# Combining expert outputs: a 0/1 selection matmul over gate-scaled rows split into high and low float32r parts, with the buffers re-laid for it

A Trainium2 kernel in raw Bass, reviewed for correctness before it was run.

## The reference

~~~python
import math
import jax
import jax.numpy as jnp
from jax import lax
import numpy as np
D_MODEL = 1024
BATCH = 1
SEQ = 256
DEPTH = 2
N_Q_HEADS = 8
N_KV_HEADS = 2
HEAD_DIM = 64
ATT_WIDTH = N_Q_HEADS * HEAD_DIM
KV_WIDTH = N_KV_HEADS * HEAD_DIM
WINDOW = 128
BLOCK = 128
ROT_DIM = HEAD_DIM // 4
ROPE_THETA = 500000.0
CONV_WIDTH = D_MODEL - ATT_WIDTH
CONV_GROUPS = 8
CONV_K = 3
MIX_WIDTH = ATT_WIDTH + CONV_WIDTH
Q_END = ATT_WIDTH
K_END = Q_END + KV_WIDTH
V_END = K_END + KV_WIDTH
B_END = V_END + CONV_WIDTH
C_END = B_END + CONV_WIDTH
IN_WIDTH = C_END + CONV_WIDTH
D_FF_DENSE = 2816
N_EXPERTS = 8
TOP_K = 2
D_FF_EXPERT = 3584
N_DENSE = (DEPTH + 1) // 2
N_MOE = DEPTH // 2
EPS = 1e-5
NEG_INF = -1e30
kernel_name = "hybrid_swa_shortconv_moe_encoder"
def rmsnorm(x, g):
    xf = x.astype(jnp.float32)
    y = xf * lax.rsqrt(jnp.mean(xf * xf, axis=-1, keepdims=True) + EPS)
    return (y * g.astype(jnp.float32)).astype(x.dtype)
def rope_tables(positions):
    inv_freq = ROPE_THETA ** (-jnp.arange(0, ROT_DIM, 2, dtype=jnp.float32) / ROT_DIM)
    ang = positions.astype(jnp.float32)[..., None] * inv_freq
    return jnp.cos(ang)[:, :, None, :], jnp.sin(ang)[:, :, None, :]
def partial_rope(t, cos, sin):
    tf = t.astype(jnp.float32)
    x1 = tf[..., : ROT_DIM // 2]
    x2 = tf[..., ROT_DIM // 2: ROT_DIM]
    rot = jnp.concatenate([x1 * cos - x2 * sin, x2 * cos + x1 * sin], axis=-1)
    return jnp.concatenate([rot, tf[..., ROT_DIM:]], axis=-1).astype(t.dtype)
def window_attention(q, k, v, sink):
    b, s = q.shape[0], q.shape[1]
    nb = s // BLOCK
    g = N_Q_HEADS // N_KV_HEADS
    qb = q.reshape(b, nb, BLOCK, N_KV_HEADS, g, HEAD_DIM)
    def band(t):
        tp = jnp.pad(t, ((0, 0), (BLOCK, BLOCK), (0, 0), (0, 0)))
        tp = tp.reshape(b, nb + 2, BLOCK, N_KV_HEADS, HEAD_DIM)
        return jnp.concatenate([tp[:, :-2], tp[:, 1:-1], tp[:, 2:]], axis=2)
    kb, vb = band(k), band(v)
    scores = jnp.einsum('bnqkgd,bnskd->bnkgqs', qb, kb).astype(jnp.float32) * (HEAD_DIM ** -0.5)
    blk = jnp.arange(nb)[:, None, None] * BLOCK
    qpos = blk + jnp.arange(BLOCK)[None, :, None]
    kpos = blk - BLOCK + jnp.arange(3 * BLOCK)[None, None, :]
    valid = (jnp.abs(qpos - kpos) <= WINDOW) & (kpos >= 0) & (kpos < s)
    scores = jnp.where(valid[None, :, None, None], scores, NEG_INF)
    sink_b = sink.astype(jnp.float32).reshape(1, 1, N_KV_HEADS, g, 1, 1)
    m = jnp.maximum(jnp.max(scores, axis=-1, keepdims=True), sink_b)
    p = jnp.exp(scores - m)
    denom = jnp.sum(p, axis=-1, keepdims=True) + jnp.exp(sink_b - m)
    probs = (p / denom).astype(v.dtype)
    out = jnp.einsum('bnkgqs,bnskd->bnqkgd', probs, vb)
    return out.reshape(b, s, ATT_WIDTH)
def short_conv(bg, cg, u, w):
    z = cg * u
    zp = jnp.pad(z, ((0, 0), (1, 1), (0, 0)))
    conv = zp[:, :-2] * w[0] + zp[:, 1:-1] * w[1] + zp[:, 2:] * w[2]
    return bg * conv
def mixer(h, cos, sin, w_in, conv_w, sink, att_out_g, conv_out_g, w_out):
    b, s, _ = h.shape
    proj = h @ w_in
    q = proj[..., :Q_END].reshape(b, s, N_Q_HEADS, HEAD_DIM)
    k = proj[..., Q_END:K_END].reshape(b, s, N_KV_HEADS, HEAD_DIM)
    v = proj[..., K_END:V_END].reshape(b, s, N_KV_HEADS, HEAD_DIM)
    bg = proj[..., V_END:B_END]
    cg = proj[..., B_END:C_END]
    u = proj[..., C_END:]
    q = partial_rope(q, cos, sin)
    k = partial_rope(k, cos, sin)
    y_att = rmsnorm(window_attention(q, k, v, sink), att_out_g)
    y_conv = rmsnorm(short_conv(bg, cg, u, conv_w), conv_out_g)
    return jnp.concatenate([y_att, y_conv], axis=-1) @ w_out
def swiglu(t, w_gate, w_up, w_down):
    return (jax.nn.silu(t @ w_gate) * (t @ w_up)) @ w_down
def moe_swiglu(h, w_router, w_gate, w_up, w_down):
    b, s, d = h.shape
    t = h.reshape(b * s, d)
    logits = (t @ w_router).astype(jnp.float32)
    top_val, top_idx = lax.top_k(logits, TOP_K)
    gates = jax.nn.softmax(top_val, axis=-1)
    combine = jnp.sum(jax.nn.one_hot(top_idx, N_EXPERTS, dtype=jnp.float32) * gates[..., None], axis=1)
    out = jnp.zeros_like(t)
    for e in range(N_EXPERTS):
        out = out + combine[:, e:e + 1].astype(t.dtype) * swiglu(t, w_gate[e], w_up[e], w_down[e])
    return out.reshape(b, s, d)
def setup_inputs(seed: int = 0) -> dict:
    key = jax.random.key(seed)
    ks = jax.random.split(key, 20)
    f32 = jnp.float32
    def nrm(k, shape, fan_in):
        return jax.random.normal(k, shape, f32) * (fan_in ** -0.5)
    def gain(k, shape):
        return 1.0 + 0.05 * jax.random.normal(k, shape, f32)
    x = jax.random.normal(ks[0], (BATCH, SEQ, D_MODEL), f32)
    positions = jnp.broadcast_to(jnp.arange(SEQ, dtype=jnp.int32), (BATCH, SEQ))
    return {
        "x": x,
        "positions": positions,
        "mix_norm_g": gain(ks[1], (DEPTH, D_MODEL)),
        "w_in": nrm(ks[2], (DEPTH, D_MODEL, IN_WIDTH), D_MODEL),
        "conv_w": nrm(ks[3], (DEPTH, CONV_K, CONV_WIDTH), CONV_K),
        "sink": 0.5 * jax.random.normal(ks[4], (DEPTH, N_Q_HEADS), f32),
        "att_out_g": gain(ks[5], (DEPTH, ATT_WIDTH)),
        "conv_out_g": gain(ks[6], (DEPTH, CONV_WIDTH)),
        "w_out": nrm(ks[7], (DEPTH, MIX_WIDTH, D_MODEL), MIX_WIDTH),
        "ffn_norm_g": gain(ks[8], (DEPTH, D_MODEL)),
        "dense_w_gate": nrm(ks[9], (N_DENSE, D_MODEL, D_FF_DENSE), D_MODEL),
        "dense_w_up": nrm(ks[10], (N_DENSE, D_MODEL, D_FF_DENSE), D_MODEL),
        "dense_w_down": nrm(ks[11], (N_DENSE, D_FF_DENSE, D_MODEL), D_FF_DENSE),
        "router_w": nrm(ks[12], (N_MOE, D_MODEL, N_EXPERTS), D_MODEL),
        "moe_w_gate": nrm(ks[13], (N_MOE, N_EXPERTS, D_MODEL, D_FF_EXPERT), D_MODEL),
        "moe_w_up": nrm(ks[14], (N_MOE, N_EXPERTS, D_MODEL, D_FF_EXPERT), D_MODEL),
        "moe_w_down": nrm(ks[15], (N_MOE, N_EXPERTS, D_FF_EXPERT, D_MODEL), D_FF_EXPERT),
        "final_norm_g": gain(ks[16], (D_MODEL,)),
    }
def reference(x, positions, mix_norm_g, w_in, conv_w, sink, att_out_g, conv_out_g, w_out,
              ffn_norm_g, dense_w_gate, dense_w_up, dense_w_down, router_w,
              moe_w_gate, moe_w_up, moe_w_down, final_norm_g):
    cos, sin = rope_tables(positions)
    for layer in range(DEPTH):
        h = rmsnorm(x, mix_norm_g[layer])
        x = x + mixer(h, cos, sin, w_in[layer], conv_w[layer], sink[layer],
                      att_out_g[layer], conv_out_g[layer], w_out[layer])
        h = rmsnorm(x, ffn_norm_g[layer])
        j = layer // 2
        if layer % 2 == 0:
            x = x + swiglu(h, dense_w_gate[j], dense_w_up[j], dense_w_down[j])
        else:
            x = x + moe_swiglu(h, router_w[j], moe_w_gate[j], moe_w_up[j], moe_w_down[j])
    return rmsnorm(x, final_norm_g)
_drawn_inputs = setup_inputs
def setup_inputs(seed=0):
    import zlib
    import numpy as np
    out = dict(_drawn_inputs(seed))
    spreads = {}
    factors = {'sink': 6.027}
    for name, (base, spread) in spreads.items():
        noise = np.random.default_rng([zlib.crc32(name.encode()), seed]).standard_normal(out[name].shape)
        drawn = base * np.exp(spread * noise) if base else spread * noise
        out[name] = jnp.asarray(drawn.astype(out[name].dtype))
    for name, factor in factors.items():
        out[name] = (out[name] * factor).astype(out[name].dtype)
    return out
~~~

## The kernel before

This version passed the check below.

Parts that the change does not touch are left out, as marked.

~~~python
from contextlib import ExitStack
import numpy as np
import concourse.bass as bass
from concourse import mybir
ALU = mybir.AluOpType
ACT = mybir.ActivationFunctionType
AX = mybir.AxisListType.X
F32 = mybir.dt.float32
F32R = mybir.dt.float32r
I32 = mybir.dt.int32
U32 = mybir.dt.uint32
P = 128
D = 1024
KT = D // P
SEQ = 256
NT = SEQ // P
NH, NKV, HD = 8, 2, 64
AW = NH * HD
KVW = NKV * HD
CW = D - AW
CT = CW // P
QKV = AW + 2 * KVW
ROT = HD // 4
HR = ROT // 2
WINDOW = 128
THETA = 500000.0
EPS = 1e-5
NEG = -1e30
FD = 2816
NE = 8
FE = 3584
HALF = 256
BLK = 2 * HALF
RING = 6
PW = 1024
MIX_UNITS = [("q", 4, 0, 1), ("kv", 2, 1, 1), ("c", 4, 2, 1), ("u", 4, 3, 1), ("b", 4, 0, 1),
             ("out0", 4, 1, 2), ("out1", 4, 2, 2)]
OUT_ORDER = (2, 3, 0, 1)
MIX_FIRST = {}
MIX_PIECES = 0
# ... lines 41 to 47 left out
DH = FD // HALF
D_PIECES = 6 * DH
MIX_BASE = [0, MIX_PIECES + D_PIECES]
DENSE_BASE = MIX_PIECES
CAPS = (160, 128, 96, 96, 96, 64, 64, 32)
PAIRS = ((0, 7), (1, 6), (3, 4), (2, 5))
NP = len(PAIRS)
NB = 4
BN = FE // NB
DT = BN // P
UNITS = 2
KU = KT // UNITS
HALF_TILES = (4, DT - 4)
STEPS = [(p, w, b) for p in range(NP) for b in range(NB) for w in range(2)]
NS = len(STEPS)
PS = 2 * NB
UCOLS = KU * BN
SLOTS = 192
GT = SEQ // 64
WIDE = 128
SLOTS_FIRST = 7
SLOTS_AFTER = 9
WP = 4
# ... lines 71 to 81 left out
ROW_OF = {(0, 0, 0): (0, 0), (0, 0, 1): (0, 64), (0, 0, 2): (1, 32), (0, 1, 0): (1, 0),
# ... lines 83 to 87 left out
SUM_OF = {(0, 0, 0): (3, 0), (0, 0, 1): (4, 0), (0, 0, 2): (6, 0), (0, 1, 0): (6, 256),
# ... lines 89 to 114 left out
GROUPS = {(p, w): sorted((Group(p, w, i) for i in range(group_count(p, w))), key=lambda g: g.wide)
# ... lines 116 to 125 left out
def wide_groups(s):
    return [g for g in groups_of(s) if g.wide]
def tile_rows(p, tile):
    return max(g.row + g.n for w in range(2) for g in GROUPS[p, w] if g.tile == tile)
SUMS = [0]
WIDE_SUMS = [0]
SMALL_SUMS = [0]
EARLY_SUMS = [0]
# ... lines 134 to 146 left out
UNIT_ORDER = [x for _s in range(NS + 1) for x in unit_order(_s) if 0 <= x[1] < NS]
FIRST_UNIT = {}
FIRST_PIECE = {}
N_UNITS = 0
N_PIECES = 0
# ... lines 152 to 158 left out
UNIT_READ = [len(small_groups(_s)) > 0 for _what, _s in UNIT_ORDER for _ in range(UNITS)]
UNIT_LOADS = [2 if _what == "d" and wide(_s) else 1 for _what, _s in UNIT_ORDER for _ in range(UNITS)]
UNIT_LOADS[0] = 0
LAST_WIDE = max(FIRST_PIECE)
SLOT, BEFORE, LANDED = [], [], []
# ... lines 164 to 175 left out
PIECE_UNIT = {}
PIECE_USES = {}
# ... lines 178 to 207 left out
    return None
EXTRA = {}
for _p in range(NP):
    for _n in range(3 * PS):
        if extra_kind(_p, _n) is not None:
            EXTRA[_p, _n] = len(EXTRA) + 1
ANY_PARTS = ((slice(0, P), slice(0, P * HALF_TILES[1])), (slice(0, 64), slice(P * HALF_TILES[1], P * HALF_TILES[0])))
ANY_COLS = P * HALF_TILES[1] + 64
LAST_BANKS = (7, 0, 1, 5)
FIRST_BANKS = (3, 4, 6, 7)
CONSTS = 7
POOL_STEPS = 7 + NE + 5
def build_trunk(nc, x_d, pos_d, mix_g, w_in, conv_w, sink, att_g, conv_g, w_out, ffn_g, dg, du, dd,
                router, eg, eu, ed, final_g, out_d):
    ctx = ExitStack()
    with ctx:
        def sb(name, shape, dt=F32):
            return ctx.enter_context(nc.sbuf_tensor(name, shape, dt))
        front = ExitStack()
        def front_sb(name, shape, dt=F32):
            return front.enter_context(nc.sbuf_tensor(name, shape, dt))
        def sem(name):
            return ctx.enter_context(nc.semaphore(name))
        bank = [ctx.enter_context(nc.psum_tensor(f"bank{i}", [P, 512], F32)) for i in range(8)]
        x = sb("x", [P, NT, D])
        xn = sb("xn", [P, NT, D])
        gain_rows = sb("gain_rows", [P, D])
        zeros = sb("zeros", [P, 512], F32R)
        ident = sb("ident", [P, P])
        ones = sb("ones", [P, P])
        before = sb("before", [P, P])
        iota = sb("iota", [P, SEQ])
        limits = sb("limits", [P, NE])
# ... lines 241 to 303 left out
        with ExitStack() as one:
            at_hi.append(one.enter_context(nc.sbuf_tensor("at_hi1", [P, 512], F32R)))
            at_lo.append(one.enter_context(nc.sbuf_tensor("at_lo1", [P, 512], F32R)))
# ... lines 307 to 316 left out
        def sb_in(stack, name, shape, dt=F32):
            return stack.enter_context(nc.sbuf_tensor(name, shape, dt))
# ... lines 319 to 322 left out
        ring_after = sb("ring_after", [P, after_cols])
        with ExitStack() as one:
            wide_acts = [[sb_in(one, f"wide_{part}{p}", [P, KT, WIDE], F32R) for part in ("hi", "lo")]
                         for p in range(NP) if wide_pair(p)]
        with ExitStack() as one:
            all_acts = sb_in(one, "all_acts", [P, KT, SEQ])
        late_acts = [sb(f"late_acts{p}", [P, 2 * KT * WIDE]) for p in range(2, NP)]
        first_acts = [sb(f"first_acts{p}", [P, KT * 64]) for p in range(2)]
        with ExitStack() as one:
            g_silu = sb_in(one, "g_silu", [P, 512])
            g_gated = sb_in(one, "g_gated", [P, 512])
            g_at = [sb_in(one, f"g_at{g}", [P, 512]) for g in range(GT)]
        silu_buf = sb("silu_buf", [P, BN + BN // 4])
        at_buf = sb("at_buf", [P, 3 * (BN // 4)])
        with ExitStack() as one:
            at_wide_hi = sb_in(one, "at_wide_hi", [P, 2, 512], F32R)
            at_wide_lo = sb_in(one, "at_wide_lo", [P, 2, 512], F32R)
        at_late = sb("at_late", [P, 2048])
        yt = sb("yt", [P, 2, D])
        gselT = sb("gselT", [P, 2, SEQ])
        sel_buf = sb("sel_buf", [P, NT * SEQ])
        gsel = sb("gsel", [P, 2, NT, P])
        def flat(u):
            k = SLOT[u]
            if k < SLOTS_FIRST:
                return ring[:, k, :]
# ... lines 349 to 387 left out
        unit_in = [sem(f"unit_in{n}") for n in range(4)]
        down_in = [sem(f"down_in{n}") for n in range(2)]
        hi_done, lo_done, piece_used = sem("hi_done"), sem("lo_done"), sem("piece_used")
        x_in = [sem("x_in0"), sem("x_in1")]
        consts_in = sem("consts_in")
        gain_in = sem("gain_in")
        router_in = sem("router_in")
        stored = sem("stored")
        pool_done = sem("pool_done")
        dve_step, act_step = sem("dve_step"), sem("act_step")
        trig_arg = sem("trig_arg")
        trig_done = sem("trig_done")
        x_changed = sem("x_changed")
# ... lines 401 to 462 left out
        OUT_BANKS = ((2, 4), (6, 0))
        TURN_BANKS = (2, 7)
        CMS = 6
        ROUTE_X = (2, 3, 2, 3)
        LOGIT_T = (4, 5)
        LOGITS = (7, 0)
        KEY, RANKS, GAIN = 6, 1, 5
# ... lines 470 to 481 left out
        def _(sp):
# ... lines 483 to 573 left out
            for t in range(NT):
                for c in range(2):
                    half = slice(c * 512, (c + 1) * 512)
                    sp.wait_ge(final_done, 2 * t + c + 1)
                    sp.dma_start(out_d[0, t * P:(t + 1) * P, half], xn[:, t, half]).then_inc(stored, 16)
            sp.wait_ge(stored, 64)
        @block.gpsimd
        def _(pool):
# ... lines 582 to 586 left out
            link(nc.gpsimd.memset(ident[:, :], 0.0))
            pool.wait_ge(pool_done, n)
            nc.gpsimd.affine_select(out=ident[:, :], in_=ident[:, :], compare_op=ALU.not_equal, fill=1.0,
                                    base=0, pattern=[[-1, P]], channel_multiplier=1).then_inc(ident_done, 1)
            nc.gpsimd.dma_start(g_ffn[:, :, :], ffn_g.rearrange("l (p k) -> p l k", k=KT)).then_inc(consts_in, 16)
            nc.gpsimd.dma_start(g_att[:, :, :], att_g.rearrange("l (p k) -> p l k", k=4)).then_inc(consts_in, 16)
            nc.gpsimd.dma_start(g_conv[:, :, :], conv_g.rearrange("l (p k) -> p l k", k=CT)).then_inc(consts_in, 16)
            for layer in range(2):
                nc.gpsimd.dma_start(cw[:, layer], conv_w[layer].rearrange("w (p k) -> p w k", k=CT)).then_inc(consts_in, 16)
            nc.gpsimd.dma_start(sink_sb[:, :, :], sink.partition_broadcast(P)).then_inc(consts_in, 16)
            nc.gpsimd.dma_start(g_route[:, :], ffn_g[1].rearrange("(k p) -> k p", k=KT)).then_inc(consts_in, 16)
            link(nc.gpsimd.memset(rout[:, :, :], 0.0))
            link(nc.gpsimd.memset(ones[:, :], 1.0))
# ... lines 600 to 603 left out
            for e in range(NE):
                link(nc.gpsimd.memset(limits[:, e:e + 1], float(NE * (CAPS[e] + 1))))
            pool.wait_ge(pool_done, n)
            link(nc.gpsimd.affine_select(out=mask[:, 0, :], in_=mask[:, 0, :], compare_op=ALU.is_ge, fill=NEG,
                                         base=WINDOW, pattern=[[-1, SEQ]], channel_multiplier=1))
# ... lines 609 to 614 left out
            link(nc.gpsimd.iota(down_from[:, :], [[-1, NE]], base=NE - 1, channel_multiplier=0,
                                allow_small_or_imprecise_dtypes=True))
            assert n == POOL_STEPS
            nc.gpsimd.dma_start(rout[:, :, 0:NE], router[0].rearrange("(k p) e -> p k e", k=KT)).then_inc(router_in, 16)
            nc.gpsimd.dma_start(gain_rows[:, :], ffn_g[1].partition_broadcast(P)).then_inc(gain_in, 16)
            pool.wait_ge(gain_in, 16)
            pool.wait_ge(xg_done, 4)
            nc.gpsimd.dma_start(gain_rows[:, :], final_g.partition_broadcast(P)).then_inc(gain_in, 16)
        @block.scalar
        def _(act):
            def copy(out, in_, **kw):
                return nc.scalar.activation(out, in_, ACT.Copy, **kw)
            def split_hi(n, src, ring, width=PW):
                if not isinstance(n, int) or n >= RING:
# ... lines 629 to 632 left out
                elif len(src.shape) == 4:
                    out = out.rearrange("p (k g c) -> p k g c", k=src.shape[1], g=src.shape[2])
                copy(out, src).then_inc(hi_done, 1)
            def mix_pieces(layer, a, b):
                for name, pieces, buf, _ in MIX_UNITS:
# ... lines 638 to 667 left out
            def norm_hi(n, gain, banks):
# ... lines 669 to 672 left out
                for b in range(4):
                    act.wait_ge(xT_done, 4 * n + b + 1)
                    for k in (2 * b, 2 * b + 1):
                        copy(act_hi[:, k, :], bank[banks[b]][:, (k % 2) * 256:(k % 2) * 256 + 256],
                             scale=gain[:, k:k + 1]).then_inc(xThi_done, 1)
                    if n == 0 and b == 0:
                        mix_pieces(0, 0, 1)
# ... lines 680 to 685 left out
            def probT_copy(layer, t):
                act.wait_ge(probT_done, 2 * layer + t + 1)
                for b in range(2):
                    copy(probT[:, b * 512:(b + 1) * 512], bank[b][:, :]).then_inc(probT_out_a, 1)
            def mixer(layer):
                base = MIX_BASE[layer]
# ... lines 692 to 705 left out
                for t in range(NT):
                    copy(qkv[:, t, 0:AW].rearrange("p (c g d) -> p g c d", g=NKV, d=HD),
                         bank[4 + t][:, :].rearrange("p (g c d) -> p g c d", g=NKV, d=HD),
                         scale=rstd[:, t:t + 1]).then_inc(qkv_out, 1)
                pieces(10, 12)
                if layer == 0:
# ... lines 712 to 714 left out
                for t in range(NT):
                    copy(qkv[:, t, AW:QKV], bank[6 + t][:, 0:256], scale=rstd[:, t:t + 1]).then_inc(qkv_out, 1)
                pieces(12, 14)
                used(9)
                for t in range(NT):
                    copy(z[:, t, :], bank[4 + t][:, :], scale=rstd[:, t:t + 1]).then_inc(c_out, 1)
                act.wait_ge(qkT_done, layer + 1)
                for b in range(2):
# ... lines 723 to 759 left out
                nc.scalar.activation(std_c[:, :], bank[CMS][:, 0:NT], ACT.Sqrt, bias=eps[:, 0:1],
                                     scale=1.0 / CW).then_inc(cstd_done, 1)
                pieces(24, 26)
            def gu_src(s, half, q):
# ... lines 764 to 770 left out
            def dense():
# ... lines 772 to 785 left out
                def turned(h, half):
                    act.wait_ge(gT_done, h + 1)
                    copy(at_hi[half][:, :], bank[TURN_BANKS[half]][:, :]).then_inc(atTh_done, 1)
                gu_pieces_hi(b0, b0, 0, 0, 2, 4)
                norm_stats(1, 4)
# ... lines 791 to 823 left out
            def experts_by_size():
                def turned_out(s, j):
                    n = P * HALF_TILES[j]
                    act.wait_ge(turn_done, wide_turned(s, j))
                    copy(at_wide_hi[:, j, 0:n], bank[2][:, 0:n]).then_inc(at_done, 1)
                def hi_pieces(what, u, q0=0, q1=4):
                    i = (u - FIRST_UNIT[what, 0]) % UNITS
                    if q0 == 0 and u > 0:
                        act.wait_ge(ring_in[SLOT[u]], LANDED[u])
                    for q in range(q0, q1):
# ... lines 834 to 840 left out
                        a, b = piece_cols(what, i, q)
                        copy(w_hi[:, n % WP, 0:b - a], flat(u)[:, a:b]).then_inc(w_hi_done, 1)
                def silu_of(s, i):
                    g = groups_of(s)[i]
# ... lines 845 to 852 left out
                    if i == 0 and s > 0:
                        act.wait_ge(small_at_done, SMALL_SUMS[s])
                    out, gate = e_silu(s, g)[:, 0:n], bank[g.gate][:, 0:n]
                    if not g.wide:
                        out, gate = out.rearrange("p (t j) -> p t j", j=32), turn_order(s, gate)
                    nc.scalar.activation(out, gate, ACT.Silu).then_inc(e_silu_done, 1)
                m = pair_slots(0)
                for c in range(4):
                    act.wait_ge(first_gather, c + 1)
                    got = bank[FIRST_BANKS[c]][:, 0:2 * m].rearrange("p (k n) -> p k n", k=2)
                    copy(wide_acts[0][0][:, 2 * c:2 * c + 2, :], got[:, :, 0:WIDE])
                    copy(acts[0][:, 2 * c:2 * c + 2, :], got[:, :, WIDE:m]).then_inc(first_plain, 1)
                    if c < 2:
                        hi_pieces("g", 0, c, c + 1)
                for s in range(NS + 1):
                    turns = len(wide_groups(s - 1)) if s > 0 else 0
                    if s < NS and wide(s):
                        hi_pieces("g", FIRST_UNIT["g", s], 0 if s > 0 else 2)
                        hi_pieces("g", FIRST_UNIT["g", s] + 1)
                        for i in range(len(small_groups(s))):
                            silu_of(s, i)
                        hi_pieces("u", FIRST_UNIT["u", s], 0, 3)
                        for i in range(len(small_groups(s)), len(groups_of(s))):
# ... lines 876 to 881 left out
                        turned_out(s - 1, 1)
                        for i in range(1, len(groups_of(s))):
                            silu_of(s, i)
                    elif s < NS:
                        for i in range(len(groups_of(s))):
                            silu_of(s, i)
                    if s > 0 and wide(s - 1):
                        for u in range(FIRST_UNIT["d", s - 1], last_unit("d", s - 1) + 1):
                            hi_pieces("d", u)
                def last_rows_out(g):
                    for c in range(2, 4):
                        ins = copy(yt[g.row:g.row + 32, g.tile, c * 256:(c + 1) * 256],
                                   bank[g.acc][32 * c:32 * c + 32, g.acc_col:g.acc_col + 256])
                    return ins
                act.wait_ge(unit_used, last_unit("d", NS - 2) + 1)
                for g in GROUPS[NP - 1, 0]:
                    ins = last_rows_out(g)
                ins.then_inc(y_last, 1)
                act.wait_ge(first_sum_done, 1)
                last_rows_out(GROUPS[NP - 1, 1][0])
                act.wait_ge(unit_used, N_UNITS)
                last_rows_out(GROUPS[NP - 1, 1][1]).then_inc(y_last, 1)
            def experts_of_any_size():
                for s in range(NS + 1):
                    if s < NS:
                        for c in range(4):
                            act.wait_ge(all_gathered, 4 * s + c + 1)
                            copy(all_acts[:, 2 * c:2 * c + 2, :],
                                 bank[c][:, :].rearrange("p (k n) -> p k n", k=2)).then_inc(all_acts_done, 1)
                    if s > 0:
                        act.wait_ge(all_gT_done, s)
                        copy(gselT[:, :, :], bank[7][:, :].rearrange("p (h n) -> p h n", h=2)).then_inc(all_gT_out, 1)
                    if s < NS:
                        for g in range(GT):
# ... lines 916 to 919 left out
                            act.wait_ge(all_turn_done, GT * s + g + 1)
                            copy(g_at[g][:, 0:ANY_COLS], bank[2][:, 0:ANY_COLS]).then_inc(all_at_done, 1)
            def last_norm():
                nc.scalar.activation(table_warm[:, :], eps[:, :], ACT.Sqrt)
                for t in range(NT):
# ... lines 925 to 930 left out
                    nc.scalar.activation(std[:, t:t + 1], ss[:, t:t + 1], ACT.Sqrt, bias=eps[:, 0:1],
                                         scale=1.0 / D).then_inc(std_done, 1)
            def experts():
                act.wait_ge(plan_done, 1)
# ... lines 935 to 953 left out
            for t in range(NT):
                nc.scalar.activation(gexp[:, t:t + 1], gdiff[:, t:t + 1], ACT.Exp,
                                     scale=rstd[:, t:t + 1]).then_inc(gexp_done, 1)
            experts()
        @block.vector
        def _(dve):
# ... lines 960 to 965 left out
            def split_lo(n, src, ring, width=PW):
# ... lines 967 to 970 left out
                elif len(src.shape) == 4:
                    out, h = (a.rearrange("p (k g c) -> p k g c", k=src.shape[1], g=src.shape[2]) for a in (out, h))
                v.tensor_tensor(out, src, h, ALU.subtract).then_inc(lo_done, 1)
            def mix_pieces(layer, a, b):
                for name, pieces, buf, _ in MIX_UNITS:
# ... lines 976 to 983 left out
            def norm_scale(n):
                dve.wait_ge(sumsq_done, 4 * (n + 1))
                link(v.tensor_tensor(ss[:, :], ss_part[:, :, 0], ss_part[:, :, 1], ALU.add))
                v.tensor_scalar(ss[:, :], ss[:, :], 1.0 / D, EPS, ALU.mult, ALU.add).then_inc(ms_done, 1)
                dve.wait_ge(std_done, n + 1)
                v.reciprocal(rstd[:, :], std[:, :]).then_inc(rstd_done, 1)
                dve.wait_ge(rstd_done, n + 1)
            def norm_lo(n, gain, banks):
                for k in range(KT):
                    dve.wait_ge(xThi_done, KT * n + 2 * (k // 2) + 2)
                    v.scalar_tensor_tensor(out=act_lo[:, k, :], in0=bank[banks[k // 2]][:, (k % 2) * 256:(k % 2) * 256 + 256],
                                           scalar=gain[:, k:k + 1], in1=act_hi[:, k, :],
                                           op0=ALU.mult, op1=ALU.subtract).then_inc(xTlo_done, 1)
                    if n == 0 and k == 1:
                        mix_pieces(0, 0, 1)
# ... lines 999 to 1197 left out
            def dense():
# ... lines 1199 to 1239 left out
                for t in range(NT):
# ... lines 1241 to 1244 left out
                    for c in range(2):
                        xs = x[:, t, c * 512:(c + 1) * 512]
                        v.tensor_tensor(xs, xs, bank[3 + 2 * t + c][:, :], ALU.add).then_inc(x_changed, 1)
            def route():
                for t in range(NT):
# ... lines 1250 to 1252 left out
                link(v.tensor_tensor(ss[:, :], ss_part[:, :, 0], ss_part[:, :, 1], ALU.add))
                v.tensor_scalar(ss[:, :], ss[:, :], 1.0 / D, EPS, ALU.mult, ALU.add).then_inc(ms_done, 1)
                logits = [bank[LOGITS[t]][:, 0:NE] for t in range(NT)]
                for t in range(NT):
# ... lines 1257 to 1264 left out
                link(v.tensor_tensor(oneh[:, :, :, :], iota[:, 0:NE].unsqueeze(1).unsqueeze(1).to_broadcast(shape),
                                     topf[:, :, :].rearrange("p t c -> p c t").unsqueeze(3).to_broadcast(shape),
                                     ALU.is_equal))
                v.tensor_tensor(chosen[:, :, :], oneh[:, 0], oneh[:, 1], ALU.add).then_inc(chosen_done, 1)
                dve.wait_ge(std_done, 4)
                v.reciprocal(rstd[:, :], std[:, :]).then_inc(rstd_done, 1)
                v.tensor_tensor(gdiff[:, :], top[:, :, 1], top[:, :, 0], ALU.subtract).then_inc(gdiff_done, 1)
                key = bank[KEY][:, 0:NE]
                dve.wait_ge(rank_done, 1)
# ... lines 1274 to 1314 left out
            def experts_by_size():
# ... lines 1316 to 1328 left out
                def extra(p, n):
                    if (p, n) not in EXTRA:
                        return
                    kind, a, q = extra_kind(p, n)
                    dve.wait_ge(extra_done, EXTRA[p, n])
                    if kind == "rows":
                        add_rows(q, 7).then_inc(extra_out, 1)
                    elif kind == "gates":
                        m = tile_rows(p, a)
                        v.tensor_copy(gselT[0:m, a, :], bank[7][0:m, 0:SEQ]).then_inc(extra_out, 1)
                        if a == p % 2 and p < NP - 1:
                            build_gsel(p + 1)
                    else:
                        m = pair_slots(p + 1)
                        k = slice(2 * a, 2 * a + 2)
                        got = bank[7][:, 0:2 * m].rearrange("p (k n) -> p k n", k=2)
                        if wide_pair(p + 1):
# ... lines 1346 to 1349 left out
                            got = got[:, :, WIDE:m]
                        v.tensor_copy(acts[p + 1][:, k, :], got).then_inc(extra_out, 1)
                        if a == 3 and p < NP - 2:
                            build_sel(p + 2)
                def rows_out(p, w, groups):
                    for g in groups:
# ... lines 1356 to 1358 left out
                        if (p, w, g.j) == (NP - 1, 1, 1):
                            dve.wait_ge(unit_used, N_UNITS)
                        for c in range(2 if p == NP - 1 else 4):
                            ins = v.tensor_copy(yt[g.row:g.row + 32, g.tile, c * 256:(c + 1) * 256],
                                                bank[g.acc][32 * c:32 * c + 32, g.acc_col:g.acc_col + 256])
                    ins.then_inc(y_out, 1)
                def lo_pieces(what, u, q0=0, q1=4):
                    i = (u - FIRST_UNIT[what, 0]) % UNITS
                    for q in range(q0, q1):
                        n = FIRST_PIECE[u] + q
                        a, b = piece_cols(what, i, q)
                        dve.wait_ge(w_hi_done, n + 1)
                        v.tensor_tensor(w_lo[:, n % WP, 0:b - a], flat(u)[:, a:b], w_hi[:, n % WP, 0:b - a],
                                        ALU.subtract).then_inc(w_lo_done, 1)
                def turned_lo(s, j):
                    n = P * HALF_TILES[j]
                    dve.wait_ge(at_done, wide_turned(s, j))
                    v.tensor_tensor(at_wide_lo[:, j, 0:n], bank[2][:, 0:n], at_wide_hi[:, j, 0:n],
                                    ALU.subtract).then_inc(at_lo_done, 1)
                def gate(s):
                    u = last_unit("u", s)
# ... lines 1380 to 1398 left out
                for c in range(4):
# ... lines 1400 to 1402 left out
                    v.tensor_tensor(wide_acts[0][1][:, k, :], got[:, :, 0:WIDE], wide_acts[0][0][:, k, :],
                                    ALU.subtract).then_inc(first_lo, 1)
                    if c < 2:
                        lo_pieces("g", 0, c, c + 1)
                for s in range(NS + 1):
# ... lines 1408 to 1422 left out
                        lo_pieces("u", FIRST_UNIT["u", s] + 1)
                        gate(s)
                    elif s > 0 and wide(s - 1):
                        for j in range(2):
                            turned_lo(s - 1, j)
                        extra(p, 3 * i)
                        lo_pieces("d", FIRST_UNIT["d", s - 1])
                        gate(s)
                        extra(p, 3 * i + 1)
                        lo_pieces("d", FIRST_UNIT["d", s - 1] + 1)
                        if s + 1 < NS and wide(s + 1):
                            lo_pieces("g", FIRST_UNIT["g", s + 1], 0, 2)
                    else:
                        extra(p, 3 * i)
                        if s < NS:
                            gate(s)
                        extra(p, 3 * i + 1)
                    extra(p, 3 * i + 2)
                    if s > 0 and STEPS[s - 1][2] == NB - 1 and not (s < NS - 1 and wide(s - 1) and wide(s + 1)):
                        u = last_unit("d", s - 1)
                        if s == NS:
                            dve.wait_ge(first_sum_done, 1)
                        else:
                            dve.wait_ge(unit_used, u + 1)
                        if wide(s - 1) and UNIT_READ[u]:
                            dve.wait_ge(w_used, PIECE_USES[FIRST_PIECE[u] + 3])
                        q, w = STEPS[s - 1][0:2]
                        rest = [g for g in GROUPS[q, 0] if g.wide] if w == 1 and s < NS and wide(s) else []
                        rows_out(q, w, rest + GROUPS[q, w])
                for q, b in enumerate(LAST_BANKS):
                    dve.wait_ge(last_rows, q + 1)
                    add_rows(q, b).then_inc(moe_done, 1)
            def experts_of_any_size():
                pieces_to = -1
                for s in range(NS + 1):
                    if s < NS:
                        if s > 0:
                            dve.wait_ge(all_gathered, 4 * s)
                        for t in range(NT):
                            ins = v.tensor_scalar(all_sel[:, t, :], iota[:, :], slot_r[:, t, rank_of(s):rank_of(s) + 1],
                                                  rstd[:, t:t + 1], ALU.is_equal, ALU.mult)
                        ins.then_inc(all_sel_done, 1)
                    if s > 0:
                        r = rank_of(s - 1)
                        if s > 1:
                            dve.wait_ge(all_gT_done, s - 1)
                        for h in range(2):
                            for t in range(NT):
# ... lines 1471 to 1480 left out
                        for q in range(4):
# ... lines 1482 to 1484 left out
                            ins = v.tensor_tensor(xs, xs, bank[3 + q][:, :], ALU.add)
                            ins.then_inc(all_added if s < NS else moe_done, 1)
                    if s < NS:
                        for g in range(GT):
# ... lines 1489 to 1498 left out
            def last_norm():
                def final_sum(t):
                    dve.wait_ge(final_sumsq, 2 * (t + 1))
                    v.tensor_tensor(ss[:, t:t + 1], ss_part[:, t, 0:1], ss_part[:, t, 1:2], ALU.add).then_inc(ms_done, 1)
                def final_rstd(t):
                    dve.wait_ge(std_done, 5 + t)
                    link(v.reciprocal(rstd[:, t:t + 1], std[:, t:t + 1]))
                def final_half(t, c):
                    half = slice(c * 512, (c + 1) * 512)
                    v.scalar_tensor_tensor(out=xn[:, t, half], in0=x[:, t, half], scalar=rstd[:, t:t + 1],
                                           in1=gain_rows[:, half], op0=ALU.mult, op1=ALU.mult).then_inc(final_done, 1)
                dve.wait_ge(gain_in, 32)
                final_sum(0)
                final_rstd(0)
                final_half(0, 0)
                final_sum(1)
                final_half(0, 1)
# ... lines 1516 to 1536 left out
        def _(pe):
# ... lines 1538 to 1796 left out
            def route():
# ... lines 1798 to 1802 left out
                for t in range(NT):
                    pe.wait_ge(logT_out, t + 1)
                    mm(bank[LOGITS[t]][:, 0:NE], logT[:, t, :], fold[:, :], start=True, stop=True).then_inc(logits_done, 1)
                pe.wait_ge(chosen_done, 1)
                mm(bank[KEY][:, 0:NE], eights[:, :], chosen[:, 0, :], start=False, stop=False)
                mm(bank[KEY][:, 0:NE], eights[:, :], chosen[:, 1, :], start=False, stop=True).then_inc(rank_done, 1)
                r, to = bank[RANKS], [chosen[:, t, :].bitcast(F32) for t in range(NT)]
                mm(r[:, 0:NE], before[:, :], to[0], start=True, stop=True)
                mm(r[:, NE:2 * NE], ones[:, :], to[0], start=True, stop=False)
                mm(r[:, NE:2 * NE], before[:, :], to[1], start=False, stop=True).then_inc(slots_done, 1)
            def landed(u):
                if u == 0:
# ... lines 1815 to 1818 left out
            def experts_by_size():
                def gather(p, c, b, ins=None):
                    m = pair_slots(p)
                    for i in range(2):
                        k = 2 * c + i
                        for t in range(NT):
                            ins = mm(bank[b][:, i * m:(i + 1) * m], xn[:, t, k * P:(k + 1) * P], sel[:, t, 0:m],
                                     start=t == 0, stop=t == 1)
                    return ins
                def rows(p, tile, q, b, start=True, stop=True):
                    m, t, c = tile_rows(p, tile), q // 2, q % 2
                    return mm(bank[b][:, :], gselT[0:m, tile, t * P:(t + 1) * P], yt[0:m, tile, c * 512:(c + 1) * 512],
                              start=start, stop=stop)
                def extra(p, n):
                    if (p, n) not in EXTRA:
                        return
                    kind, a, q = extra_kind(p, n)
                    if EXTRA[p, n] > 1:
                        pe.wait_ge(extra_out, EXTRA[p, n] - 1)
                    if kind == "rows":
                        pe.wait_ge(y_out, 2 * p if p % 2 == 1 or a == 1 else 2 * p - 1)
                        rows(p - 1, a, q, 7).then_inc(extra_done, 1)
                    elif kind == "gates":
                        pe.wait_ge(gsel_done, p + 1)
                        m = tile_rows(p, a)
                        for t in range(NT):
                            ins = tr(bank[7][0:m, t * P:(t + 1) * P], gsel[:, a, t, 0:m], ident[:, :])
                        ins.then_inc(extra_done, 1)
                    else:
                        pe.wait_ge(sel_done, p + 2)
                        gather(p + 1, a, 7).then_inc(extra_done, 1)
                def wide_products(s, what, i):
                    u = FIRST_UNIT[what, s] + i
# ... lines 1852 to 1927 left out
                def down(s):
# ... lines 1929 to 1932 left out
                    if b == 0 and w == 0 and p > 0:
                        pe.wait_ge(y_out, 2 * p)
                    if b == NB - 1 and w == 1 and sum_banks(p, 0) & sum_banks(p, 1):
                        pe.wait_ge(y_out, 2 * p + 1)
                    if b == 0 and w == 0:
                        for z in joint_banks(p):
# ... lines 1939 to 1961 left out
                pe.wait_ge(sel_done, 1)
                pe.wait_ge(xg_done, 4)
                for c in range(4):
                    gather(0, c, FIRST_BANKS[c]).then_inc(first_gather, 1)
                for s in range(NS):
# ... lines 1967 to 1970 left out
                    if i == 0 and p > 0:
                        pe.wait_ge(extra_out, EXTRA[p - 1, 21])
                    products(s, "g", 0)
                    if turns > 0:
# ... lines 1975 to 1984 left out
                    products(s, "u", 1)
                    if not wide(s):
                        extra(p, 3 * i + 1)
                        down(s - 1)
                    extra(p, 3 * i + 2)
                down(NS - 1)
                pe.wait_ge(y_out, 2 * NP - 1)
                pe.wait_ge(y_last, 1)
                pe.wait_ge(extra_out, EXTRA[NP - 1, 9])
                for q, b in enumerate(LAST_BANKS):
                    rows(NP - 1, 0, q, b, True, False)
                pe.wait_ge(y_out, 2 * NP)
                pe.wait_ge(y_last, 2)
                for q, b in enumerate(LAST_BANKS):
                    rows(NP - 1, 1, q, b, False, True).then_inc(last_rows, 1)
            def experts_of_any_size():
                def products(s, what, g, b):
                    for i in range(UNITS):
                        u = FIRST_UNIT[what, s] + i
                        landed(u)
                        for kl in range(KU):
# ... lines 2006 to 2014 left out
                def down(s, g):
# ... lines 2016 to 2026 left out
                    return ins
                pe.wait_ge(xg_done, 4)
                for s in range(NS + 1):
                    if s > 0:
# ... lines 2031 to 2092 left out
_INS = ["x", "positions", "mix_norm_g", "w_in", "conv_w", "sink", "att_out_g", "conv_out_g", "w_out",
        "ffn_norm_g", "dense_w_gate", "dense_w_up", "dense_w_down", "router_w",
        "moe_w_gate", "moe_w_up", "moe_w_down", "final_norm_g"]
def kernel(**inputs):
# ... lines 2097 to 2100 left out
    for name in _INS:
        a = np.ascontiguousarray(inputs[name])
        arrays[f"in_{name}"] = a
        args.append(nc.dram_tensor(f"in_{name}", a.shape, mybir.dt.from_np(a.dtype), kind="ExternalInput").ap())
    out = nc.dram_tensor("out", (1, SEQ, D), F32, kind="ExternalOutput").ap()
# ... lines 2106 to 2108 left out
~~~

## The change

The sum that returns expert rows to token order used one fp32 matmul of a gate-weighted selection matrix against `yt`. The change moves the gate onto the rows. DVE reduces the transposed gates to `slot_gate` and stores an exact 0/1 `selT`; ACT then writes the high part of `yt * slot_gate`, and DVE writes the remainder in place. PE adds two float32r products per block instead of one fp32 product. Space comes from laying `yt_hi` over `gain_rows`, `last_hi` over the late activations, `yt_lo` over `yt`, and the final norm gain over `first_acts`.

~~~diff
--- before.py
+++ after.py
@@ -210,8 +210,11 @@
 for _p in range(NP):
     for _n in range(3 * PS):
         if extra_kind(_p, _n) is not None:
             EXTRA[_p, _n] = len(EXTRA) + 1
+SPLITS = {(1, 0): 1, (2, 0): 2, (2, 1): 3, (3, 0): 4, (NP, 0): 5, (NP, 1): 6}
+def split_step(p, i):
+    return [a for q, a in SPLITS if q == p and i == (0 if p % 2 == 0 and a == 0 else 1)]
 ANY_PARTS = ((slice(0, P), slice(0, P * HALF_TILES[1])), (slice(0, 64), slice(P * HALF_TILES[1], P * HALF_TILES[0])))
 ANY_COLS = P * HALF_TILES[1] + 64
 LAST_BANKS = (7, 0, 1, 5)
 FIRST_BANKS = (3, 4, 6, 7)
@@ -230,9 +233,11 @@
             return ctx.enter_context(nc.semaphore(name))
         bank = [ctx.enter_context(nc.psum_tensor(f"bank{i}", [P, 512], F32)) for i in range(8)]
         x = sb("x", [P, NT, D])
         xn = sb("xn", [P, NT, D])
-        gain_rows = sb("gain_rows", [P, D])
+        with ExitStack() as one:
+            gain_rows = one.enter_context(nc.sbuf_tensor("gain_rows", [P, D], F32))
+        yt_hi = sb("yt_hi", [P, D], F32R)
         zeros = sb("zeros", [P, 512], F32R)
         ident = sb("ident", [P, P])
         ones = sb("ones", [P, P])
         before = sb("before", [P, P])
@@ -325,9 +330,13 @@
             wide_acts = [[sb_in(one, f"wide_{part}{p}", [P, KT, WIDE], F32R) for part in ("hi", "lo")]
                          for p in range(NP) if wide_pair(p)]
         with ExitStack() as one:
             all_acts = sb_in(one, "all_acts", [P, KT, SEQ])
+        with ExitStack() as one:
+            last_hi = sb_in(one, "last_hi", [P, D], F32R)
         late_acts = [sb(f"late_acts{p}", [P, 2 * KT * WIDE]) for p in range(2, NP)]
+        with ExitStack() as one:
+            final_gain = sb_in(one, "final_gain", [P, D])
         first_acts = [sb(f"first_acts{p}", [P, KT * 64]) for p in range(2)]
         with ExitStack() as one:
             g_silu = sb_in(one, "g_silu", [P, 512])
             g_gated = sb_in(one, "g_gated", [P, 512])
@@ -337,10 +346,15 @@
         with ExitStack() as one:
             at_wide_hi = sb_in(one, "at_wide_hi", [P, 2, 512], F32R)
             at_wide_lo = sb_in(one, "at_wide_lo", [P, 2, 512], F32R)
         at_late = sb("at_late", [P, 2048])
+        with ExitStack() as one:
+            yt_lo = sb_in(one, "yt_lo", [P, 2, D], F32R)
         yt = sb("yt", [P, 2, D])
-        gselT = sb("gselT", [P, 2, SEQ])
+        with ExitStack() as one:
+            gselT = sb_in(one, "gselT", [P, 2, SEQ])
+        selT = sb("selT", [P, 2, SEQ], F32R)
+        slot_gate = sb("slot_gate", [P, 2])
         sel_buf = sb("sel_buf", [P, NT * SEQ])
         gsel = sb("gsel", [P, 2, NT, P])
         def flat(u):
             k = SLOT[u]
@@ -390,8 +404,9 @@
         hi_done, lo_done, piece_used = sem("hi_done"), sem("lo_done"), sem("piece_used")
         x_in = [sem("x_in0"), sem("x_in1")]
         consts_in = sem("consts_in")
         gain_in = sem("gain_in")
+        y_hi_done, y_lo_done = sem("y_hi_done"), sem("y_lo_done")
         router_in = sem("router_in")
         stored = sem("stored")
         pool_done = sem("pool_done")
         dve_step, act_step = sem("dve_step"), sem("act_step")
@@ -617,10 +632,10 @@
             assert n == POOL_STEPS
             nc.gpsimd.dma_start(rout[:, :, 0:NE], router[0].rearrange("(k p) e -> p k e", k=KT)).then_inc(router_in, 16)
             nc.gpsimd.dma_start(gain_rows[:, :], ffn_g[1].partition_broadcast(P)).then_inc(gain_in, 16)
             pool.wait_ge(gain_in, 16)
-            pool.wait_ge(xg_done, 4)
-            nc.gpsimd.dma_start(gain_rows[:, :], final_g.partition_broadcast(P)).then_inc(gain_in, 16)
+            pool.wait_ge(y_lo_done, 3)
+            nc.gpsimd.dma_start(final_gain[:, :], final_g.partition_broadcast(P)).then_inc(gain_in, 16)
         @block.scalar
         def _(act):
             def copy(out, in_, **kw):
                 return nc.scalar.activation(out, in_, ACT.Copy, **kw)
@@ -855,8 +870,15 @@
                     out, gate = e_silu(s, g)[:, 0:n], bank[g.gate][:, 0:n]
                     if not g.wide:
                         out, gate = out.rearrange("p (t j) -> p t j", j=32), turn_order(s, gate)
                     nc.scalar.activation(out, gate, ACT.Silu).then_inc(e_silu_done, 1)
+                def rows_hi(p, a, half=slice(0, D)):
+                    m = tile_rows(p - 1, a)
+                    act.wait_ge(y_out, 2 * p if p % 2 == 1 or a == 1 else 2 * p - 1)
+                    if (p, a) == (2, 1):
+                        act.wait_ge(extra_done, EXTRA[p, 3])
+                    out = last_hi if (p, a) == (NP, 1) else yt_hi
+                    copy(out[0:m, half], yt[0:m, a, half], scale=slot_gate[0:m, a:a + 1]).then_inc(y_hi_done, 1)
                 m = pair_slots(0)
                 for c in range(4):
                     act.wait_ge(first_gather, c + 1)
                     got = bank[FIRST_BANKS[c]][:, 0:2 * m].rearrange("p (k n) -> p k n", k=2)
@@ -865,8 +887,11 @@
                     if c < 2:
                         hi_pieces("g", 0, c, c + 1)
                 for s in range(NS + 1):
                     turns = len(wide_groups(s - 1)) if s > 0 else 0
+                    if s < NS and not wide(s) and s % PS == 0:
+                        for a in split_step(s // PS, 0):
+                            rows_hi(s // PS, a)
                     if s < NS and wide(s):
                         hi_pieces("g", FIRST_UNIT["g", s], 0 if s > 0 else 2)
                         hi_pieces("g", FIRST_UNIT["g", s] + 1)
                         for i in range(len(small_groups(s))):
@@ -884,8 +909,11 @@
                             silu_of(s, i)
                     elif s < NS:
                         for i in range(len(groups_of(s))):
                             silu_of(s, i)
+                    if s < NS and s % PS == 1:
+                        for a in split_step(s // PS, 1):
+                            rows_hi(s // PS, a)
                     if s > 0 and wide(s - 1):
                         for u in range(FIRST_UNIT["d", s - 1], last_unit("d", s - 1) + 1):
                             hi_pieces("d", u)
                 def last_rows_out(g):
@@ -896,12 +924,18 @@
                 act.wait_ge(unit_used, last_unit("d", NS - 2) + 1)
                 for g in GROUPS[NP - 1, 0]:
                     ins = last_rows_out(g)
                 ins.then_inc(y_last, 1)
+                act.wait_ge(y_last, 1)
+                act.wait_ge(extra_done, EXTRA[NP - 1, 7])
+                rows_hi(NP, 0)
                 act.wait_ge(first_sum_done, 1)
                 last_rows_out(GROUPS[NP - 1, 1][0])
                 act.wait_ge(unit_used, N_UNITS)
                 last_rows_out(GROUPS[NP - 1, 1][1]).then_inc(y_last, 1)
+                act.wait_ge(y_last, 2)
+                for c in range(2):
+                    rows_hi(NP, 1, slice(c * 512, (c + 1) * 512))
             def experts_of_any_size():
                 for s in range(NS + 1):
                     if s < NS:
                         for c in range(4):
@@ -1334,9 +1368,10 @@
                     if kind == "rows":
                         add_rows(q, 7).then_inc(extra_out, 1)
                     elif kind == "gates":
                         m = tile_rows(p, a)
-                        v.tensor_copy(gselT[0:m, a, :], bank[7][0:m, 0:SEQ]).then_inc(extra_out, 1)
+                        v.tensor_reduce(slot_gate[0:m, a:a + 1], bank[7][0:m, 0:SEQ], AX, ALU.add)
+                        v.tensor_scalar(selT[0:m, a, :], bank[7][0:m, 0:SEQ], 0.0, None, ALU.is_gt).then_inc(extra_out, 1)
                         if a == p % 2 and p < NP - 1:
                             build_gsel(p + 1)
                     else:
                         m = pair_slots(p + 1)
@@ -1361,8 +1396,15 @@
                         for c in range(2 if p == NP - 1 else 4):
                             ins = v.tensor_copy(yt[g.row:g.row + 32, g.tile, c * 256:(c + 1) * 256],
                                                 bank[g.acc][32 * c:32 * c + 32, g.acc_col:g.acc_col + 256])
                     ins.then_inc(y_out, 1)
+                def rows_lo(p, a, c=0, half=slice(0, D)):
+                    m = tile_rows(p - 1, a)
+                    hi_of = last_hi if (p, a) == (NP, 1) else yt_hi
+                    dve.wait_ge(y_hi_done, SPLITS[p, a] + c)
+                    v.scalar_tensor_tensor(out=yt_lo[0:m, a, half], in0=yt[0:m, a, half],
+                                           scalar=slot_gate[0:m, a:a + 1], in1=hi_of[0:m, half].bitcast(F32),
+                                           op0=ALU.mult, op1=ALU.subtract).then_inc(y_lo_done, 1)
                 def lo_pieces(what, u, q0=0, q1=4):
                     i = (u - FIRST_UNIT[what, 0]) % UNITS
                     for q in range(q0, q1):
                         n = FIRST_PIECE[u] + q
@@ -1425,16 +1467,24 @@
                     elif s > 0 and wide(s - 1):
                         for j in range(2):
                             turned_lo(s - 1, j)
                         extra(p, 3 * i)
+                        for a in split_step(p, i):
+                            rows_lo(p, a)
                         lo_pieces("d", FIRST_UNIT["d", s - 1])
                         gate(s)
                         extra(p, 3 * i + 1)
                         lo_pieces("d", FIRST_UNIT["d", s - 1] + 1)
                         if s + 1 < NS and wide(s + 1):
                             lo_pieces("g", FIRST_UNIT["g", s + 1], 0, 2)
                     else:
+                        if i == 0 and s < NS:
+                            for a in split_step(p, 0):
+                                rows_lo(p, a)
                         extra(p, 3 * i)
+                        if i == 1:
+                            for a in split_step(p, 1):
+                                rows_lo(p, a)
                         if s < NS:
                             gate(s)
                         extra(p, 3 * i + 1)
                     extra(p, 3 * i + 2)
@@ -1447,9 +1497,15 @@
                         if wide(s - 1) and UNIT_READ[u]:
                             dve.wait_ge(w_used, PIECE_USES[FIRST_PIECE[u] + 3])
                         q, w = STEPS[s - 1][0:2]
                         rest = [g for g in GROUPS[q, 0] if g.wide] if w == 1 and s < NS and wide(s) else []
+                        if s == NS:
+                            dve.wait_ge(y_last, 1)
+                            rows_lo(NP, 0)
                         rows_out(q, w, rest + GROUPS[q, w])
+                dve.wait_ge(y_last, 2)
+                for c in range(2):
+                    rows_lo(NP, 1, c, slice(c * 512, (c + 1) * 512))
                 for q, b in enumerate(LAST_BANKS):
                     dve.wait_ge(last_rows, q + 1)
                     add_rows(q, b).then_inc(moe_done, 1)
             def experts_of_any_size():
@@ -1460,8 +1516,10 @@
                             dve.wait_ge(all_gathered, 4 * s)
                         for t in range(NT):
                             ins = v.tensor_scalar(all_sel[:, t, :], iota[:, :], slot_r[:, t, rank_of(s):rank_of(s) + 1],
                                                   rstd[:, t:t + 1], ALU.is_equal, ALU.mult)
+                            if s == 0 and t == 0:
+                                ins.then_inc(y_lo_done, 3)
                         ins.then_inc(all_sel_done, 1)
                     if s > 0:
                         r = rank_of(s - 1)
                         if s > 1:
@@ -1505,9 +1563,9 @@
                     link(v.reciprocal(rstd[:, t:t + 1], std[:, t:t + 1]))
                 def final_half(t, c):
                     half = slice(c * 512, (c + 1) * 512)
                     v.scalar_tensor_tensor(out=xn[:, t, half], in0=x[:, t, half], scalar=rstd[:, t:t + 1],
-                                           in1=gain_rows[:, half], op0=ALU.mult, op1=ALU.mult).then_inc(final_done, 1)
+                                           in1=final_gain[:, half], op0=ALU.mult, op1=ALU.mult).then_inc(final_done, 1)
                 dve.wait_ge(gain_in, 32)
                 final_sum(0)
                 final_rstd(0)
                 final_half(0, 0)
@@ -1826,18 +1884,20 @@
                                      start=t == 0, stop=t == 1)
                     return ins
                 def rows(p, tile, q, b, start=True, stop=True):
                     m, t, c = tile_rows(p, tile), q // 2, q % 2
-                    return mm(bank[b][:, :], gselT[0:m, tile, t * P:(t + 1) * P], yt[0:m, tile, c * 512:(c + 1) * 512],
-                              start=start, stop=stop)
+                    hi_of = last_hi if (p, tile) == (NP - 1, 1) else yt_hi
+                    to, cc = selT[0:m, tile, t * P:(t + 1) * P], slice(c * 512, (c + 1) * 512)
+                    mm(bank[b][:, :], to, hi_of[0:m, cc], start=start, stop=False)
+                    return mm(bank[b][:, :], to, yt_lo[0:m, tile, cc], start=False, stop=stop)
                 def extra(p, n):
                     if (p, n) not in EXTRA:
                         return
                     kind, a, q = extra_kind(p, n)
                     if EXTRA[p, n] > 1:
                         pe.wait_ge(extra_out, EXTRA[p, n] - 1)
                     if kind == "rows":
-                        pe.wait_ge(y_out, 2 * p if p % 2 == 1 or a == 1 else 2 * p - 1)
+                        pe.wait_ge(y_lo_done, SPLITS[p, a])
                         rows(p - 1, a, q, 7).then_inc(extra_done, 1)
                     elif kind == "gates":
                         pe.wait_ge(gsel_done, p + 1)
                         m = tile_rows(p, a)
@@ -1987,16 +2047,14 @@
                         extra(p, 3 * i + 1)
                         down(s - 1)
                     extra(p, 3 * i + 2)
                 down(NS - 1)
-                pe.wait_ge(y_out, 2 * NP - 1)
-                pe.wait_ge(y_last, 1)
                 pe.wait_ge(extra_out, EXTRA[NP - 1, 9])
+                pe.wait_ge(y_lo_done, SPLITS[NP, 0])
                 for q, b in enumerate(LAST_BANKS):
                     rows(NP - 1, 0, q, b, True, False)
-                pe.wait_ge(y_out, 2 * NP)
-                pe.wait_ge(y_last, 2)
                 for q, b in enumerate(LAST_BANKS):
+                    pe.wait_ge(y_lo_done, SPLITS[NP, 1] + q % 2)
                     rows(NP - 1, 1, q, b, False, True).then_inc(last_rows, 1)
             def experts_of_any_size():
                 def products(s, what, g, b):
                     for i in range(UNITS):
~~~

## The check

The check is the build for the chip, then a run in the instruction-level simulator with its race detector on. The run must end, and the outputs must be finite and agree with the reference within bounds. The ways it can end:

A. it passes
B. a data race: two accesses to the same memory (SBUF, PSUM or DRAM) that nothing orders, a PSUM bank conflict among them
C. a semaphore race: a wait that different increments can meet, or an increment or clear that is not ordered with a wait and can change what the wait sees
D. deadlock or hang: instructions wait on each other for ever, whether the build finds the cycle, the simulator stops, or the run times out
E. NaN or inf turns up in an output or on the way
F. wrong values: finite, but they differ from the reference by more than the check allows
G. a read of memory that was never written or still holds another tile's data, or an access out of bounds
H. the build refuses the kernel: no space, an operand or instruction that the hardware rules do not allow, or a check of the builder such as low-precision accumulation
I. the chip stops the program with an error

## The review, before the run

**In-place remainder.** `yt_lo` is allocated, released and followed by `yt` of the same size, so `rows_lo` overwrites its own `in0` at identical addresses. ACT must have read the tile first, and `dve.wait_ge(y_hi_done, SPLITS[p, a] + c)` ensures that. The next `rows_out` into the tile follows the DVE `extra` calls, which wait for PE's row matmuls.

**Counts.** ACT raises `y_hi_done` for (1,0), (2,0), (2,1), (3,0), (4,0), then twice for (4,1): 1 to 7 in `SPLITS` order. `y_lo_done` goes the same way. PE's last waits are 5, then `6 + q % 2`, and `rows` uses `c = q % 2`, so each wait covers the half it reads. DVE alone raises `y_lo_done`; the `then_inc(y_lo_done, 3)` sits in the other expert path.

**`yt_hi` reuse.**
- (2,1) overwrites what rows of (2,0) read; ACT waits `extra_done` for `EXTRA[2, 3]`.
- (2,0) and (3,0) wait on `y_out` values that DVE raises after the previous pair's extras.
- (4,0) waits `EXTRA[NP - 1, 7]`.
- (4,1) uses `last_hi`, over activations of a finished pair.
- The first write over `gain_rows` follows `xg_done` through PE's `first_gather`.

**Deadlock.** This is the doubtful place, because `extra_kind` is not shown. If odd pairs had a "rows" extra at n=3, DVE would wait for it before `rows_lo`, while PE waited for `y_lo_done`. `EXTRA[2, 3]` and `EXTRA[NP - 1, 7]` as last-row markers, with `EXTRA[NP - 1, 9]` as the last gate, fit rows at 4..7 for odd pairs and 0..7 for pair 2.
- s=9: DVE ends s=8 with `y_out` at 2; ACT does the silus, then `rows_hi`; DVE does `rows_lo` before the `d` pieces; PE needs it only at n=4, after its g and u products.
- s=16: ACT waits `y_out` 3, raised at the end of DVE's s=15. DVE splits before `extra(2, 0)`.
- s=17: `extra(2, 3)` comes first, then `rows_lo(2, 1)`, then n=4.
- Tail: DVE waits `first_sum_done`, `y_last` 1 and `y_hi_done` 5. ACT needs only `y_out` 7 and earlier PE work. Later ACT needs `y_out` 8, which DVE raises before waiting `y_last` 2. No cycle.

**`slot_gate` and `selT`.** Gates for pair p are written at n=8 (and 9 for odd p), after that pair's rows at n≤7 and its `rows_lo`. The `tensor_reduce` carries no increment, but a later DVE instruction raises `extra_out`, and ACT's `y_out` wait orders its read. PE cannot reuse bank 7 until `extra_out`. Both users take the same `tile_rows`, so no unwritten row is read. Tile 1 collects rows of two pairs and is scaled once, at (2,1) or (4,1).

**`final_gain` over `first_acts`.** It is 1024 columns over two buffers of 512. Pool waits `y_lo_done` 3, which implies `y_out` 4, so all of pair 1's products have read `acts[1]`. The final norm waits `gain_in` 32.

**PSUM.** The removed `y_out` 7 and `y_last` 1 waits are implied by `y_lo_done` 5. Start and stop flags keep one accumulation group per bank: high then low, tile 0 then tile 1.

**Numerics.** A slot holds at most one token with a positive softmax gate, so the sum equals the gate and `is_gt` gives exact 0/1. Empty slots give zero. The high/low pattern matches `norm_lo`. Both matmul operands are float32r, written as float32r.

**Build.** Only `slot_gate` adds SBUF, 8 bytes per partition before any padding, but the layout looks tight. The increment of 3 on a compute instruction is unusual: the overview page of the Trainium skill describes compute semaphores as stepping by 1. Two semaphores are added.

Least trusted: the `rows_lo` placement against the hidden extra schedule, then SBUF space.

A 80%, B 5%, C 1%, D 4%, E 1%, F 2%, G 1%, H 5%, I 1%.

Forecast: A

## The result

The version passed the check. It also gave the right result on a Trainium2 chip.

## Which parts matter

Each of these was run through the same check:

- the change without its part at lines 1509 to 1999 (from `in1=gain_rows[:, half], op0=ALU.mult, op1=ALU.mult).then_inc(final_don`) of the kernel before: read memory that it had not written, or went out of bounds ("RuntimeError: Attempt to read data for sbuf tensor gselT (id: 117) accessed memory that's potentially conflicting with /   - selT (line 228, ")

## Why

The passing run and the one run with a part left out support the explanation. Several helpers and tables, `extra_kind` among them, are left out above. Where the argument needs them, it infers their content from the visible indices.

**The remainder written over its input.** `yt_lo` is allocated and released just before `yt`, with the same shape, so `rows_lo` overwrites the rows it reads. ACT must read them first, because `rows_hi` needs the untouched rows. `dve.wait_ge(y_hi_done, SPLITS[p, a] + c)` orders this, and `rows_hi` itself starts only after its `y_out` wait. With a wait one count lower, DVE could replace the rows while ACT still read them (not run).

**Counts.** `rows_hi` raises `y_hi_done` once for each of (1,0), (2,0), (2,1), (3,0) and (4,0), and twice for (4,1). That makes 1 to 7, in the order of `SPLITS`. `rows_lo` raises `y_lo_done` in the same order. PE's final waits are 5, then `SPLITS[NP, 1] + q % 2`, which is 6 or 7. `rows` takes `c = q % 2`, so each wait covers the column half that it reads.

**One split per tile.** `split_step(4, 0)` returns `[0]`, because 4 is even. At `s == NS` the else branch is guarded by `if i == 0 and s < NS`. The single `rows_lo(NP, 0)` comes later, in the block that begins `if s == NS`. If `p` and `i` there are 4 and 0, dropping the guard would apply the in-place step twice: the second pass would scale and subtract from a remainder (not run).

**Reuse of `yt_hi`.** One buffer serves five splits.
- For (2,1), ACT waits on `EXTRA[p, 3]`, since rows of (2,0) may still be in use.
- For (2,0) and (3,0) the `y_out` waits are 3 and 6. DVE raises those after the row extras of the pair before, which DVE consumed after PE's products.
- For (4,0), ACT waits on `EXTRA[NP - 1, 7]`.
- (4,1) writes `last_hi`, so it cannot touch the rows that PE reads for tile 0.

**ACT reading its own copies.** In the tail ACT writes half of the columns of `yt` and then reads them in `rows_hi`. `act.wait_ge(y_last, 1)` and `act.wait_ge(y_last, 2)` stand between, on a semaphore that the last copy before each wait raises.

**The tail does not lock.** In code order ACT runs `rows_hi(NP, 0)` before its wait on `first_sum_done`, and it needs `y_out` 7, which DVE raises before its last step. DVE then waits for `y_last` 1 and `y_hi_done` 5, runs `rows_lo(NP, 0)`, and raises `y_out` 8 in `rows_out`. Only after that does it wait for `y_last` 2. ACT needs `y_out` 8 only for `rows_hi(NP, 1)`.

**Aliased names.** `selT` lies over `gselT`. Writer and reader therefore had to change together: the gates extra writes `selT`, and `rows` reads `selT`, `yt_hi` or `last_hi`, and `yt_lo`. The run without the later part kept the old `rows`, and the simulator refused the read of `gselT` as conflicting with `selT`. Since only `experts_by_size` writes `selT`, that run also indicates that this path was the one executed.

**The final gain.** `final_gain` is 1024 columns over two `first_acts` buffers of 512. `pool.wait_ge(y_lo_done, 3)` holds back the load, and count 3 follows `y_out` 4, after both experts of pair 1.

**Numbers.** The gate moves to the rows, `selT` is exactly 0 or 1, and high plus low carry the scaled row. The check found the result within bounds.

**Not settled.** Nothing shown says that `experts_of_any_size` ran, so `ins.then_inc(y_lo_done, 3)` is known to build only. No run removed one wait on its own, so which of them are indispensable is argued from the code.

## On a chip

On silicon, the Trainium skill's page on VectorE says, the pipeline drain between two instructions does not make a dependent read on the same engine safe. Here `y_last` and the chain from `y_out` to `y_hi_done` put semaphores between such writes and reads, and the reported Trainium2 run gave the right result. How float32r rounds on the chip rests on that run alone.

## The review in hindsight

The forecast was right. Two steps decided it. One counted `y_hi_done` and `y_lo_done` as "1 to 7 in `SPLITS` order" and matched `6 + q % 2` to the half that PE reads. The other walked the tail engine by engine to "No cycle".

It inferred the extra schedule from `EXTRA[2, 3]`, `EXTRA[NP - 1, 7]` and `EXTRA[NP - 1, 9]` and marked it as the least certain place, which was fair with `extra_kind` left out.

There are three gaps, none of which changed the outcome. The review discussed the values of `selT` but never listed that it lies over `gselT`, the very alias that stopped the run with a part left out. It did not mention the `s < NS` guard that, if `p` and `i` are 4 and 0 there, keeps `rows_lo(NP, 0)` from being issued twice. It also did not say that ACT reads back its own copies into `yt`, ordered by the new `y_last` waits.

The step of 3 on a compute instruction, which it called unusual, was accepted by the build.

## What to carry to other kernels

When a buffer is laid over another, move every writer and every reader of the same data to the new name together; the simulator refused the run that kept the old reader of `gselT`. When a result replaces its own input in place, check that every other reader of the input is waited for, and that each trip issues the step exactly once. For a split shared by three engines, write out the semaphore values for every call, and check that the last waits match the half or tile each reader uses.
